# A change to a kernel

A Trainium2 kernel in Tile. Each change is traced through the code before it is run; then its result is given, and at the end why.

## The inputs

From the reference program:

~~~python
D_MODEL = 1024
BATCH = 1
SEQ = 1024
DEPTH = 1
GRID_W = 64
D_MIX = D_MODEL
ATTN_WIDTH = D_MIX // 2
REC_WIDTH = D_MIX - ATTN_WIDTH
HEAD_DIM = 128
N_Q_HEADS = ATTN_WIDTH // HEAD_DIM
N_KV_HEADS = 2
KV_GROUPS = N_Q_HEADS // N_KV_HEADS
ROPE_THETA = 10000.0
ROPE_AXIS_DIM = HEAD_DIM // 2
Q_BLOCK = 128
REC_HEAD_DIM = 128
N_REC_HEADS = REC_WIDTH // REC_HEAD_DIM
REC_CHUNK = 64
D_FF = 2816
EPS = 1e-6
IN_SPLITS = (N_Q_HEADS * HEAD_DIM,
             N_KV_HEADS * HEAD_DIM,
             N_KV_HEADS * HEAD_DIM,
             REC_WIDTH,
             REC_WIDTH,
             REC_WIDTH,
             REC_WIDTH,
             REC_WIDTH)
D_IN_MIX = 512 + 256 + 256 + 5 * 512
kernel_name = "hybrid_gqa_hgrn2_macaron_encoder"
_drawn_inputs = setup_inputs
def setup_inputs(seed: int = 0) -> dict:
    key = jax.random.key(seed)
    ks = jax.random.split(key, 16)
    nrm = lambda k, shape, s: jax.random.normal(k, shape, jnp.float32) * s
    gain = lambda k, shape: 1.0 + 0.02 * jax.random.normal(k, shape, jnp.float32)
    return {
        "x": nrm(ks[0], (BATCH, SEQ, D_MODEL), 1.0),
        "ffn1_norm": gain(ks[1], (DEPTH, D_MODEL)),
        "ffn1_w_in": nrm(ks[2], (DEPTH, D_MODEL, 2 * D_FF), D_MODEL ** -0.5),
        "ffn1_w_out": nrm(ks[3], (DEPTH, D_FF, D_MODEL), D_FF ** -0.5),
        "mix_norm": gain(ks[4], (DEPTH, D_MODEL)),
        "w_in_mix": nrm(ks[5], (DEPTH, D_MODEL, D_IN_MIX), D_MODEL ** -0.5),
        "attn_q_norm": gain(ks[6], (DEPTH, HEAD_DIM)),
        "attn_k_norm": gain(ks[7], (DEPTH, HEAD_DIM)),
        "attn_out_norm": gain(ks[8], (DEPTH, ATTN_WIDTH)),
        "rec_lb_logits": nrm(ks[9], (2, DEPTH + 1, REC_WIDTH), 0.5),
        "rec_out_norm": gain(ks[10], (DEPTH, REC_HEAD_DIM)),
        "w_out_mix": nrm(ks[11], (DEPTH, D_MIX, D_MODEL), D_MIX ** -0.5),
        "ffn2_norm": gain(ks[12], (DEPTH, D_MODEL)),
        "ffn2_w_in": nrm(ks[13], (DEPTH, D_MODEL, 2 * D_FF), D_MODEL ** -0.5),
        "ffn2_w_out": nrm(ks[14], (DEPTH, D_FF, D_MODEL), D_FF ** -0.5),
        "final_norm": gain(ks[15], (DEPTH, D_MODEL)),
    }
def setup_inputs(seed=0):
    import zlib
    import numpy as np
    out = dict(_drawn_inputs(seed))
    spreads = {}
    factors = {'ffn1_norm': 4.564,
     'attn_q_norm': 5.253,
     'attn_k_norm': 5.18,
     'attn_out_norm': 5.48,
     'rec_out_norm': 7.65,
     'ffn2_norm': 8.0,
     'final_norm': 2.865}
    for name, (base, spread) in spreads.items():
        noise = np.random.default_rng([zlib.crc32(name.encode()), seed]).standard_normal(out[name].shape)
        drawn = base * np.exp(spread * noise) if base else spread * noise
        out[name] = __import__('jax').numpy.asarray(drawn.astype(out[name].dtype))
    for name, factor in factors.items():
        out[name] = (out[name] * factor).astype(out[name].dtype)
    return out
~~~

## The kernel

This version passes the check below. Parts that the changes do not touch are left out, as marked.

~~~python
from contextlib import ExitStack
from itertools import count
import numpy as np
import concourse.bacc as _bacc
import concourse.bass as bass
import concourse.tile as tile
from concourse import mybir
from concourse.bass_utils import run_bass_kernel_spmd as _run
from concourse.masks import make_identity
F32 = mybir.dt.float32
F32R = mybir.dt.float32r
I32 = mybir.dt.int32
U8 = mybir.dt.uint8
AF = mybir.ActivationFunctionType
ALU = mybir.AluOpType
AX = mybir.AxisListType
PSUM = bass.MemoryType.PSUM
P = 128
T = 1024
D = 1024
NT = T // P
NK = D // P
DFF = 2816
NF = DFF // P
HD = 128
NQ = 4
NKV = 2
NREC = 4
NCH = T // P
EPS = 1e-6
RS_SCALE = 2.0 ** -28
RS_MAGIC = 0x5F3759DF - (1 << 23) - (1 << 31)
WHOLE = (slice(0, D),)
HALVES = (slice(0, D // 2), slice(D // 2, D))
LEVELS = (1, 2, 4, 8, 16, 32, 64)
C_AQ, C_AK, C_AV = 0, 512, 768
C_RQ, C_RF, C_RB, C_RI, C_RG = 1024, 1536, 2048, 2560, 3072
class Trunk:
    def __init__(self, ctx, tc, io):
        self.tc, self.nc, self.io = tc, tc.nc, io
        nc = self.nc
        pool = lambda name, **kw: ctx.enter_context(tc.tile_pool(name=name, **kw))
        self.const = pool("const", bufs=1)
        self.gpool = pool("gains", bufs=1)
        self.stat = pool("stat", bufs=4)
        self.dpool = pool("scratch", bufs=1, space=bass.MemoryType.DRAM)
        self.ident = self.const.tile([P, P], F32, name="ident")
        make_identity(nc, self.ident)
        self.banks = {}
    def open_psum(self, ctx, prefix, **spec):
        for tag, (bufs, width) in spec.items():
            pool = ctx.enter_context(
                self.tc.tile_pool(name=f"{prefix}_{tag}", bufs=bufs, space=PSUM, reuse_waits="tile")
            )
            self.banks[tag] = (pool, width)
    def ps(self, name, tag="pp"):
        pool, width = self.banks[tag]
        return pool.tile([P, width], F32, name=name, tag=tag)
    def rstd(self, ss, n, width, tag):
        nc = self.nc
        work = self.stat.tile([P, 9, n], F32, name=f"rs_{tag}", tag=f"rs{n}")
# ... lines 62 to 79 left out
        return w
    def split(self, hl, src, lo_engine=None):
        nc = self.nc
        nc.scalar.copy(hl[:, 0, :], src)
        (lo_engine or nc.vector).tensor_sub(hl[:, 1, :], src, hl[:, 0, :].bitcast(F32))
    def gain_row(self, name):
        g = self.gpool.tile([P, D], F32, name=f"g_{name}", tag="gain")
        self.nc.sync.dma_start(g, self.io[name].partition_broadcast(P))
        return g
    def new_h(self, name):
        return [
            [self.hpool.tile([P, NK, 512], F32R, name=f"{name}_{half}_{j}", tag="h") for j in range(2)]
            for half in range(2)
        ]
    def row_rstd(self, x, junk, name, parts=WHOLE):
        n = len(parts)
        ss = self.stat.tile([P, n], F32, name=f"ss_{name}", tag=f"ss{n}")
        for i, cols in enumerate(parts):
            self.nc.scalar.activation(
                junk[:, cols], x[:, cols], AF.Square, accum_out=ss[:, i : i + 1]
            )
        if n == 2:
            self.nc.vector.tensor_add(ss[:, 0:1], ss[:, 0:1], ss[:, 1:2])
        return self.rstd(ss[:, 0:1], 1, D, name)
    def norm_rows(self, x, gain, xn, name, parts=WHOLE, junk=None):
        r = self.row_rstd(x, xn if junk is None else junk, name, parts)
        for cols in parts:
            self.nc.vector.scalar_tensor_tensor(
                out=xn[:, cols], in0=x[:, cols], scalar=r, in1=gain[:, cols],
                op0=ALU.mult, op1=ALU.mult,
            )
    def rows_to_h(self, xn, h, t, name, tag="ph"):
        nc = self.nc
        width = self.banks[tag][1]
        half, c = divmod(t, 4)
        sl = slice(c * P, (c + 1) * P)
        for j in range(D // width):
            pt = self.ps(f"pt_{name}_{t}_{j}", tag)
            n = width // P
            for k in range(n):
                i = (j * n + k) * P
                nc.tensor.transpose(pt[:, k * P : (k + 1) * P], xn[:, i : i + P], self.ident)
            ptv = pt.rearrange("p (k t) -> p k t", t=P)
            hi, lo = (h[half][i][:, j * n : (j + 1) * n, sl] for i in range(2))
            nc.scalar.copy(hi, ptv)
            nc.vector.tensor_sub(lo, ptv, hi.bitcast(F32))
    def load_split(self, src, shape, name, pool=None, tag="whl", lo_engine=None):
        raw = self.wpool.tile([P, 1024], F32, name=f"raw_{name}", tag="raw")
        self.nc.sync.dma_start(raw.rearrange("p (a b) -> p a b", b=shape[1]), src)
        hl = (pool or self.wpool).tile([P, 2, 1024], F32R, name=f"hl_{name}", tag=tag)
        self.split(hl, raw, lo_engine)
        return hl
    def proj_T(self, out, hl, h, half, cols=slice(0, 512)):
        nc = self.nc
        for k in range(NK):
            ks = slice(k * P, (k + 1) * P)
            for i, (a, b) in enumerate(((0, 0), (0, 1), (1, 0))):
                nc.tensor.matmul(
                    out, hl[:, a, ks], h[half][b][:, k, cols],
                    start=(k == 0 and i == 0), stop=(k == NK - 1 and i == 2),
                )
    def bank(self, name):
        return self.ps(name, "u")
    def t_ops(self, T, even, odd, i, name):
        nc = self.nc
        lo, hi = slice(0, 512), slice(512, 1024)
        sums = self.sums
        t1 = sums.tile([P, 512], F32, name=f"t1_{name}_{i}", tag="s")
        t2 = sums.tile([P, 512], F32, name=f"t2_{name}_{i}", tag="s")
        t3 = sums.tile([P, 512], F32, name=f"t3_{name}_{i}", tag="s")
        t4 = sums.tile([P, 512], F32, name=f"t4_{name}_{i}", tag="s")
        srcs = {"B11": even[:, lo], "B21": even[:, hi], "T2": t2, "B22": odd[:, hi],
                "T4": t4, "T3": t3, "T1": t1}
        nc.vector.tensor_sub(t1, odd[:, lo], even[:, lo])
        nc.gpsimd.tensor_sub(t3, odd[:, hi], odd[:, lo])
        nc.vector.tensor_sub(t2, odd[:, hi], t1)
        nc.gpsimd.tensor_sub(t4, t2, even[:, hi])
        for key, src in srcs.items():
            pt = self.bank(f"pt_{name}_{key}_{i}")
            for k in range(4):
                ks = slice(k * P, (k + 1) * P)
                nc.tensor.transpose(pt[:, ks], src[:, ks], self.ident)
            ptv = pt.rearrange("p (k t) -> p k t", t=P)
            h, l = (T[key][:, j, :, i * P : (i + 1) * P] for j in range(2))
            nc.scalar.copy(h, ptv)
            nc.vector.tensor_sub(l, ptv, h.bitcast(F32))
    def ffn_up(self, name, T, act, early, stage):
        nc = self.nc
        w_in = self.io[f"{name}_w_in"].rearrange("(k p) c -> p k c", p=P)
        def weights(f, nm):
            raw = []
            for j in range(2):
                r = self.raw.tile([P, 1024], F32, name=f"raw_in_{nm}_{j}", tag="raw")
                nc.sync.dma_start(
                    r.rearrange("p (a b) -> p a b", b=P),
                    w_in[:, :, j * DFF + f * P : j * DFF + (f + 1) * P],
                )
                raw.append(r)
            a11, a12, a21, a22 = (raw[j][:, k * 512 : (k + 1) * 512] for j in range(2) for k in range(2))
            s1, s2, s3, s4 = (
                self.sums.tile([P, 512], F32, name=f"s{i}_{nm}", tag="s") for i in range(1, 5)
            )
            nc.gpsimd.tensor_add(s1, a21, a22)
            nc.gpsimd.tensor_sub(s2, s1, a11)
            nc.gpsimd.tensor_sub(s3, a11, a21)
            nc.gpsimd.tensor_sub(s4, a12, s2)
            ops = {}
            for key, src in (("A11", a11), ("A12", a12), ("S2", s2), ("A22", a22), ("S3", s3),
                             ("S1", s1), ("S4", s4)):
                hl = self.wop.tile([P, 2, 512], F32R, name=f"hl_in_{nm}_{key}", tag="wop")
                self.split(hl, src)
                ops[key] = hl
            return ops
        def product(ps, A, B, cols, first, last=True):
            for k in range(4):
                ks = slice(k * P, (k + 1) * P)
                for i, (a, b) in enumerate(((0, 0), (0, 1), (1, 0))):
                    nc.tensor.matmul(
                        ps, A[:, a, ks], B[:, b, k, cols],
                        start=(first and k == 0 and i == 0), stop=(k == 3 and i == 2),
                        skip_group_check=True,
                    )
        def unit(f, cols, nm):
            n = cols.stop - cols.start
            A = weights(f, nm)
            tile_ = lambda what: self.cc.tile([P, 512], F32, name=f"{what}_{nm}", tag="c")[:, :n]
            snap_ = lambda what: self.snap.tile([P, 512], F32, name=f"{what}_{nm}", tag="n")[:, :n]
            bk = lambda what: self.bank(f"{what}_{nm}")[:, :n]
            a = bk("pa")
            product(a, A["A11"], T["B11"], cols, True)
            p1 = snap_("p1")
            nc.scalar.copy(p1, a)
            yield
            b = bk("pb")
            product(b, A["A12"], T["B21"], cols, True)
            g0 = tile_("g0")
            nc.vector.tensor_add(g0, b, p1)
            nc.scalar.activation(g0, g0, AF.Silu)
            product(a, A["S2"], T["T2"], cols, False)
            u2 = snap_("u2")
            nc.scalar.copy(u2, a)
            c = bk("pc")
            product(c, A["A22"], T["T4"], cols, True)
            product(a, A["S3"], T["T3"], cols, False)
            u3 = snap_("u3")
            nc.scalar.copy(u3, a)
            up0 = tile_("up0")
            nc.vector.tensor_sub(up0, u3, c)
            nc.vector.tensor_mul(g0, g0, up0)
            av = act[f].rearrange("p (h t) -> p h t", h=2)
            nc.sync.dma_start(av[:, 0, cols], g0)
            d = bk("pd")
            product(d, A["S1"], T["T1"], cols, True)
            up1 = tile_("up1")
            nc.vector.tensor_add(up1, d, u3)
            yield
            product(d, A["S4"], T["B22"], cols, False)
            g1 = tile_("g1")
            nc.vector.tensor_add(g1, d, u2)
            nc.scalar.activation(g1, g1, AF.Silu)
            nc.vector.tensor_mul(g1, g1, up1)
            nc.sync.dma_start(av[:, 1, cols], g1)
            yield
        todo = [(f, slice(g * 256, (g + 1) * 256), g) for g in range(2) for f in range(early)]
        todo += [(f, slice(0, 512), None) for f in range(early, NF)]
        before, staged = None, -1
        for f, cols, g in todo:
            if g is not None and g != staged:
                with self.tc.high_priority():
                    stage(g)
                staged = g
            u = unit(f, cols, f"{name}_{f}_{g}")
            next(u)
            if before:
                next(before)
            next(u)
            before = u
        next(before)
    def ffn_down(self, name, act, load, done, finish=None):
        nc = self.nc
        w_out = self.io[f"{name}_w_out"]
        tail = 4
        def operands(f, g):
            raw = self.raw.tile([P, 1024], F32, name=f"raw_out_{name}_{f}_{g}", tag="raw")
            nc.sync.dma_start(raw, w_out[f * P : (f + 1) * P, :])
            ar = self.ar.tile([P, 2, 256], F32, name=f"raw_act_{name}_{f}_{g}", tag="ar")
            nc.sync.dma_start(
                ar, act[f].rearrange("p (h t) -> p h t", h=2)[:, :, g * 256 : (g + 1) * 256]
            )
            ah = self.ah.tile([P, 2, 512], F32R, name=f"hl_act_{name}_{f}_{g}", tag="ah")
            self.split(ah, ar.rearrange("p h t -> p (h t)"))
            wo = []
            for d in range(2):
                hl = self.wop.tile([P, 2, 512], F32R, name=f"hl_out_{name}_{f}_{g}_{d}", tag="wop")
                self.split(hl, raw[:, d * 512 : (d + 1) * 512])
                wo.append(hl)
            return ah, wo
        def step(f, t, ops, py):
            ah, wo = ops
            o = (t % 2) * 256 + (t % 4) // 2 * P
            for d in range(2):
                for i, (a, b) in enumerate(((0, 0), (0, 1), (1, 0))):
                    nc.tensor.matmul(
                        py[d], ah[:, a, o : o + P], wo[d][:, b, :],
                        start=(f == 0 and i == 0), stop=(f == NF - 1 and i == 2),
                    )
        for g in range(2):
            tiles = range(4 * g, 4 * g + 4)
            py = {t: [self.bank(f"py_{name}_{t}_{d}") for d in range(2)] for t in tiles}
            x = {}
            late = []
            for f in range(NF):
                ops = operands(f, g)
                if f == 2:
                    for t in tiles:
                        x[t] = load(t)
                if f < NF - tail:
                    for t in tiles:
                        step(f, t, ops, py[t])
                else:
                    late.append((f, ops))
            for t in tiles:
                for f, ops in late:
                    step(f, t, ops, py[t])
                for d in range(2):
                    ds = slice(d * 512, (d + 1) * 512)
                    nc.vector.scalar_tensor_tensor(
                        out=x[t][:, ds], in0=py[t][d], scalar=0.5, in1=x[t][:, ds],
                        op0=ALU.mult, op1=ALU.add,
                    )
                done(t, x[t])
        if finish:
            finish()
    def vectors(self, tmp):
        nc, io = self.nc, self.io
        n_lb = 2 * 2 * NREC
        rows = tmp.tile([n_lb + NQ, P], F32, name="rows", tag="x")
        nc.sync.dma_start(rows[:n_lb, :], io["rec_lb_logits"].rearrange("s j (h p) -> (s j h) p", p=P))
        nc.sync.dma_start(rows[n_lb:, :], io["attn_out_norm"].rearrange("(h p) -> h p", p=P))
        pt = self.ps("rows_T", "u")
        n = n_lb + NQ
        nc.tensor.transpose(pt[:, :n], rows, self.ident[:n, :n])
        cols = self.const.tile([P, n], F32, name="cols")
        nc.vector.tensor_copy(cols, pt[:, :n])
        self.attn_gain = cols[:, n_lb:n]
        lg = cols[:, :n_lb].rearrange("p (s j h) -> p s j h", j=2, h=NREC)
        mx = self.const.tile([P, 2, 1, NREC], F32, name="lb_max")
        nc.vector.tensor_max(mx, lg[:, :, 0:1, :], lg[:, :, 1:2, :])
        e = self.const.tile([P, 2, 2, NREC], F32, name="lb_exp")
        for j in range(2):
            nc.vector.tensor_sub(e[:, :, j : j + 1, :], lg[:, :, j : j + 1, :], mx)
        nc.scalar.activation(e, e, AF.Exp)
        den = self.const.tile([P, 2, 1, NREC], F32, name="lb_den")
        nc.vector.tensor_add(den, e[:, :, 0:1, :], e[:, :, 1:2, :])
        nc.vector.reciprocal(den, den)
        self.lb = self.const.tile([P, 2, 1, NREC], F32, name="lb")
        nc.vector.tensor_mul(self.lb, e[:, :, 0:1, :], den)
        self.one_lb = self.const.tile([P, 2, 1, NREC], F32, name="one_lb")
        nc.vector.tensor_scalar(self.one_lb, self.lb, -1.0, 1.0, ALU.mult, ALU.add)
        self.masks = self.const.tile([P, len(LEVELS), P], U8, name="masks")
        mf = tmp.tile([P, len(LEVELS), P], F32, name="masks_f", tag="x")
        nc.sync.dma_start(mf, io["level_masks"].rearrange("l s t -> s l t"))
        nc.vector.tensor_copy(self.masks, mf)
        self.ones = self.const.tile([P, 1], F32, name="ones")
        nc.vector.memset(self.ones, 1.0)
        self.small = {}
        for key in ("attn_q_norm", "attn_k_norm", "rec_out_norm"):
            g = self.const.tile([P, HD], F32, name=f"g_{key}")
            nc.sync.dma_start(g, io[key].partition_broadcast(P))
            self.small[key] = g
        gq = self.small["attn_q_norm"]
        nc.vector.tensor_scalar_mul(gq, gq, HD ** -0.5)
    def scratch(self, name, shape):
        return self.dpool.tile(list(shape), F32, name=f"d_{name}", tag=f"d_{name}")
# ... lines 354 to 356 left out
        hl = [
            self.load_split(w[:, 4 * j : 4 * j + 4, c0 : c0 + 256], (4, 256), f"{name}_w{j}")
            for j in range(2)
        ]
# ... lines 361 to 372 left out
    def rec_proj(self, h, n, pools):
        nc = self.nc
        w = self.io["w_in_mix"].rearrange("(k p) c -> p k c", p=P)
        q = pools["q"].tile([P, T], F32, name=f"rq_{n}", tag="q")
        f = pools["f"].tile([P, 2, T], F32, name=f"rf_{n}", tag="f")
# ... lines 378 to 392 left out
    def hgrn(self, n, q, f, v, pools, out):
# ... lines 394 to 396 left out
        x = pools["x"].tile([P, 3, 2, T], F32, name=f"hx_{n}", tag="x")
        pair = lambda buf, kq: x[:, buf, kq, :].rearrange("p (b two) -> p b two", two=2)
# ... lines 399 to 407 left out
        kd = pools["t4"].tile([P, T], F32, name=f"kd_{n}", tag="t4")
        nc.gpsimd.tensor_add(kd, x[:, 0, 0, :], x[:, 1, 0, :])
        pd = self.ps(f"diag_{n}", "ph")
# ... lines 411 to 413 left out
        a = pools["A"].tile([P, T], F32, name=f"A_{n}", tag="A")
        nc.scalar.copy(a, pd)
        av = a.rearrange("p (c t) -> p c t", t=P)
        tot, cur = f, 0
        rest = x[:, 1]
        for lv, hw in enumerate(LEVELS):
# ... lines 420 to 456 left out
            new = pools["tot"].tile([P, 3, nt], F32, name=f"tot_{n}_{hw}", tag=f"tot{lv % 2}")
# ... lines 458 to 466 left out
        for j, src in enumerate((fk_bq, bk_fq)):
# ... lines 468 to 471 left out
            t = pools["t4"].tile([P, T], F32, name=f"kt_{n}_{j}", tag="t4")
# ... lines 473 to 503 left out
        o = pools["t4"].tile([P, T], F32, name=f"on_{n}", tag="t4")
# ... lines 505 to 508 left out
    def head_norm(self, o, ps, n, gain, name):
        nc = self.nc
        nc.scalar.activation(o, ps, AF.Square)
        ov = o.rearrange("p (c e) -> p c e", e=HD)
        ss = self.stat.tile([P, n], F32, name=f"ss_{name}", tag="ss8")
        nc.vector.tensor_reduce(ss, ov, AX.X, ALU.add)
        r = self.rstd(ss, n, HD, name)
        nc.vector.tensor_mul(
            ov, ps.rearrange("p (c e) -> p c e", e=HD), r.unsqueeze(2).broadcast_to([P, n, HD])
        )
        nc.gpsimd.tensor_mul(ov, ov, gain.unsqueeze(1).broadcast_to([P, n, HD]))
    def mixer_in(self, h, pools, d):
        nc = self.nc
        v = pools["v"].tile([P, NCH, 512], F32, name="v_rec", tag="v")
# ... lines 523 to 528 left out
        def roped(dst, gain, c0, name):
            def evac(half, ps):
                x, xs = (
                    pools["st"].tile([P, T], F32, name=f"{name}{half}_{i}", tag="st") for i in range(2)
                )
                rope = pools["rope"].tile([P, 2, 4, HD], F32, name=f"rope_{name}{half}", tag="rope")
# ... lines 535 to 560 left out
        def plain(dst, c0, func, name):
            def evac(half, ps):
                x = pools["st"].tile([P, 4, 256], F32, name=f"{name}{half}", tag="st")
                nc.scalar.activation(x, ps, func)
                nc.sync.dma_start(
                    dst[half][:, c0 : c0 + 256].rearrange("(t p) c -> p t c", p=P), x
                )
            return evac
        def aq(c):
            self.natural(h, C_AQ + c * 256, f"aq{c}",
                         roped(d["q"], self.small["attn_q_norm"], c * 256, f"aq{c}"))
        def ak():
            self.natural(h, C_AK, "ak", roped(d["k"], self.small["attn_k_norm"], 0, "ak"))
        def av():
            self.natural(h, C_AV, "av", plain(d["v"], 0, AF.Copy, "av"))
        def rg(c):
            self.natural(h, C_RG + c * 256, f"rg{c}", plain(d["g"], c * 256, AF.Silu, f"rg{c}"))
        fill = [[], [lambda: aq(0)], [lambda: aq(1)], [ak], [av, lambda: rg(0), lambda: rg(1)]]
# ... lines 579 to 586 left out
    def attention(self, d, pools, gain2):
        nc, io = self.nc, self.io
        s4 = lambda name, tag: pools[tag].tile([P, 1024], F32, name=name, tag=tag)
        w_out = io["w_out_mix"]
        def out_units(r0, name, lo_engine):
            units = []
            for j in range(4):
                r = r0 + j * P
                src = w_out[r : r + P, :].rearrange("p (a b) -> p a b", b=1024)
                where = (pools["wo"], "wo") if j == 3 else (None, "whl")
                units.append(self.load_split(src, (1, 1024), f"{name}{j}", *where, lo_engine=lo_engine))
            return units
        kT = self.hpool.tile([P, 2, NKV, T], F32R, name="kT", tag="h")
        vt = self.hpool.tile([P, 2, 2, 1024], F32R, name="v_attn", tag="h")
        def k_tile(kv):
            raw = s4(f"kraw{kv}", "xn" if kv else "p")
            for tp in range(4):
                nc.sync.dma_start(
                    raw[:, tp * 256 : (tp + 1) * 256].rearrange("p (t e) -> p t e", e=HD),
                    d["k"][tp][:, kv * HD : (kv + 1) * HD].rearrange("(t p) e -> p t e", p=P),
                )
            pt = self.ps(f"kTp{kv}")
            for t in range(NT):
                nc.tensor.transpose(pt[:, t * P : (t + 1) * P], raw[:, t * P : (t + 1) * P], self.ident)
            self.split(kT[:, :, kv, :], pt)
        def v_tiles():
            for j in range(2):
                raw = s4(f"vraw{j}", "p")
                nc.sync.dma_start(
                    raw.rearrange("p (t c) -> p t c", c=256),
                    d["v"][j].rearrange("(t p) c -> p t c", p=P),
                )
                self.split(vt[:, j], raw)
        def q_tile(tp):
# ... lines 621 to 629 left out
            qT = pools["qT"].tile([P, 2, 1024], F32R, name=f"qT{tp}", tag="qT")
            self.split(qT, pt)
            return qT
        def softmax(tp, n, tt, qT):
# ... lines 634 to 645 left out
            neg_max = self.stat.tile([P, 1], F32, name=f"nmax{nm}", tag="nmax")
            nc.vector.tensor_reduce(neg_max, ps, AX.X, ALU.max, negate=True)
            p = s4(f"p{nm}", "p")
            den = self.stat.tile([P, 1], F32, name=f"den{nm}", tag="den")
            nc.scalar.activation(p, ps, AF.Exp, bias=neg_max, accum_out=den)
            rd = self.stat.tile([P, 1], F32, name=f"rd{nm}", tag="rd")
# ... lines 652 to 655 left out
        def transposed(p, out, tp, n, tt, j):
            pt = self.ps(f"ptp{tp}_{n}_{tt}_{j}", "b")
            for t in range(4):
                i = (j * 4 + t) * P
                nc.tensor.transpose(pt[:, t * P : (t + 1) * P], p[:, i : i + P], self.ident)
            src = pt.rearrange("p (s t) -> p s t", t=P)
            hi, lo = (out[j][:, i, :, tt * P : (tt + 1) * P] for i in range(2))
            nc.scalar.copy(hi, src)
            nc.vector.tensor_sub(lo, src, hi.bitcast(F32))
        def values(tp, n, pT, oT, sq):
# ... lines 666 to 684 left out
            else:
                s1 = pools["sq"].tile([P, 256], F32, name=f"sq{tp}_{n}", tag="sq")
                nc.scalar.activation(s1, ps, AF.Square)
                nc.gpsimd.tensor_add(sq, sq, s1)
        def project(lhs, units, name, evac):
            for dd in range(2):
                ds = slice(dd * 512, (dd + 1) * 512)
                py = self.ps(f"{name}_{dd}", "o")
                for n in range(4):
                    for i, (a, b) in enumerate(((0, 0), (0, 1), (1, 0))):
                        nc.tensor.matmul(
                            py, lhs(a, n), units[n][:, b, ds],
                            start=(n == 0 and i == 0), stop=(n == 3 and i == 2),
                        )
                evac(ds, py)
        def rec_out(t, units):
# ... lines 701 to 713 left out
            rT = pools["rT"].tile([P, 2, 512], F32R, name=f"recT{t}", tag="rT")
# ... lines 715 to 719 left out
            nc.sync.dma_start(d["x2"][t], x1)
        def attn_scale(tp, sq):
            pss = self.ps(f"oss{tp}", "o")
            for tt in range(2):
                nc.tensor.matmul(
                    pss[:, tt : tt + 1], sq[:, tt * P : (tt + 1) * P], self.ones, start=True, stop=True
                )
            return self.rstd(pss[:, 0:2], 2, NQ * HD, f"ao{tp}")
        def attn_out(tp, tt, oT, r, units):
            t = tp * 2 + tt
            x = s4(f"x2_{t}", "xs")
# ... lines 731 to 740 left out
        def to_ffn(t, x):
            xn = pools["xn"].tile([P, D], F32, name=f"xn_n2_{t}", tag="xn")
            self.norm_rows(x, gain2, xn, f"n2_{t}")
            nc.sync.dma_start(d["xn2"][t], xn)
        rec_units = out_units(NQ * HD, "wor", nc.vector)
        seq = [(tp, n, tt) for tp in range(4) for n in range(NQ) for tt in range(2)]
        qT, oT, sq, p, pT, scale = {}, {}, {}, {}, {}, {}
        units, late = None, []
        def stage_a(i):
            tp, n, tt = seq[i]
            if (n, tt) == (0, 0):
                oT[tp] = pools["oT"].tile([P, 2, NQ, 256], F32R, name=f"oT{tp}", tag="oT")
                sq[tp] = pools["sq"].tile([P, 256], F32, name=f"ssq{tp}", tag="ssq")
            return softmax(tp, n, tt, qT[tp])
        def finish_a(i, steps):
            for p[i] in steps:
                pass
# ... lines 758 to 764 left out
        for i, (tp, n, tt) in enumerate(seq):
# ... lines 766 to 770 left out
            if tt == 0:
                pT[i] = [
                    pools["pt"].tile([P, 2, 4, 256], F32R, name=f"pT{tp}_{n}_{j}", tag="pt")
# ... lines 774 to 798 left out
def open_pools(ctx, tc, prefix, **spec):
    return {
        key: ctx.enter_context(tc.tile_pool(name=f"{prefix}_{key}", bufs=bufs, reuse_waits="tile"))
        for key, bufs in spec.items()
    }
def trunk_kernel(tc, io):
    nc = tc.nc
    with ExitStack() as ctx:
# ... lines 807 to 815 left out
        out, x_in = rows(io["out"]), rows(io["x"])
        keys = ("B11", "B21", "T2", "B22", "T4", "T3", "T1")
        def ffn(ctx, name, xn_pair, load, done, d_spec, opened=None, finish=None):
            tile_pool = lambda c, key, bufs: c.enter_context(
                tc.tile_pool(name=f"{name}_{key}", bufs=bufs, reuse_waits="tile")
            )
            k.open_psum(ctx, name, u=(8, 512))
            k.raw, k.wop = tile_pool(ctx, "raw", 5), tile_pool(ctx, "wop", 10)
            with ExitStack() as up:
                k.T, k.sums, k.snap, k.cc = (
                    tile_pool(up, key, n) for key, n in (("T", 7), ("s", 6), ("n", 3), ("c", 4))
                )
                ops = {
                    key: k.T.tile([P, 2, 4, 512], F32R, name=f"{name}_{key}", tag="T") for key in keys
                }
                def stage(g):
                    for i in (2 * g, 2 * g + 1):
                        k.t_ops(ops, *xn_pair(i), i, name)
                k.ffn_up(name, ops, act, 2, stage)
            with ExitStack() as down:
                k.ar, k.ah = tile_pool(down, "ar", 4), tile_pool(down, "ah", 6)
                pools = open_pools(down, tc, f"{name}_d", **d_spec)
                if opened:
                    opened(pools)
                k.ffn_down(name, act, lambda t: load(pools, t), lambda t, x: done(pools, t, x), finish)
        hstack = ExitStack()
        hm, xns = [], {}
        with ExitStack() as c1:
            gain = k.gain_row("ffn1_norm")
            def pair1(i):
                x = []
                for t in (2 * i, 2 * i + 1):
                    xt = k.raw.tile([P, D], F32, name=f"x_{t}", tag="raw")
                    nc.sync.dma_start(xt, x_in[t])
                    x.append(xt)
                for xt, t in zip(x, (2 * i, 2 * i + 1)):
                    junk = k.wop.tile([P, D], F32R, name=f"junk_{t}", tag="wop").bitcast(F32)
                    k.norm_rows(xt, gain, xt, f"n0_{t}", junk=junk)
                return x
            def load1(pools, t):
                xt = pools["x"].tile([P, D], F32, name=f"x0_{t}", tag="x")
                nc.sync.dma_start(xt, x_in[t])
                return xt
            gain_m = []
            def opened1(pools):
                k.hpool = hstack.enter_context(
                    tc.tile_pool(name="hm", bufs=4, side="right", reuse_waits="tile")
                )
                hm.extend(k.new_h("hm"))
                gain_m.append(k.gain_row("mix_norm"))
                k.vectors(pools["x"])
            def done1(pools, t, x):
                nc.sync.dma_start(d["x1"][t], x)
                xns[t] = pools["xn"].tile([P, D], F32, name=f"xn_n1_{t}", tag="xn")
                k.norm_rows(x, gain_m[0], xns[t], f"n1_{t}", HALVES)
                if t >= 4:
                    k.rows_to_h(xns[t - 4], hm, t - 4, "n1", "u")
            def finish1():
                for t in range(4, NT):
                    k.rows_to_h(xns[t], hm, t, "n1", "u")
            ffn(c1, "ffn1", pair1, load1, done1, dict(x=4, xn=5), opened1, finish1)
        with hstack, ExitStack() as c2:
            k.wpool = c2.enter_context(tc.tile_pool(name="w2", bufs=3, reuse_waits="tile"))
            pools = open_pools(c2, tc, "m1", st=2, t4=2, v=1, x=1, A=1, rope=1, tot=1, q=2, f=2)
            k.open_psum(c2, "m1", pp=(2, 1024), ph=(2, 1024))
            k.mixer_in(hm, pools, d)
        with ExitStack() as c3:
            k.wpool = c3.enter_context(tc.tile_pool(name="w3", bufs=3, reuse_waits="tile"))
            k.hpool = c3.enter_context(tc.tile_pool(name="kv", bufs=2, reuse_waits="tile"))
            pools = open_pools(
                c3, tc, "m2", pt=3, qT=1, oT=2, xs=2, wo=1, x1=1, rT=1, rg=2, xn=2, p=3, sq=1
            )
            k.open_psum(c3, "m2", pp=(2, 1024), b=(2, 512), o=(2, 512))
            gain2 = k.gain_row("ffn2_norm")
            k.attention(d, pools, gain2)
        with ExitStack() as c4:
            gain3 = k.gain_row("final_norm")
            def pair2(i):
                x = []
                for t in (2 * i, 2 * i + 1):
                    xt = k.raw.tile([P, D], F32, name=f"xn2_{t}", tag="raw")
                    nc.sync.dma_start(xt, d["xn2"][t])
                    x.append(xt)
                return x
            def load2(pools, t):
                xt = pools["x"].tile([P, D], F32, name=f"x3_{t}", tag="x")
                nc.sync.dma_start(xt, d["x3"][t])
                return xt
            def done2(pools, t, x):
                junk = pools["x"].tile([P, D], F32, name=f"junk2_{t}", tag="junk")
                parts = HALVES if t == NT - 1 else WHOLE
                k.norm_rows(x, gain3, x, f"fin_{t}", parts, junk)
                for cols in parts:
                    nc.sync.dma_start(out[t][:, cols], x[:, cols])
            ffn(c4, "ffn2", pair2, load2, done2, dict(x=8))
_INS = (
# ... lines 912 to 919 left out
    ar = (t // 64).astype(f)[:, None] * inv[None, :].astype(f)
# ... lines 921 to 932 left out
def layout(inputs):
    arrays = {}
    for name in _INS:
        a = np.asarray(inputs[name])
        arrays[name] = np.ascontiguousarray(a if name == "rec_lb_logits" else a[0])
    arrays.update(shape_constants())
    return arrays
def kernel(**inputs):
    nc = _bacc.Bacc("TRN2", target_bir_lowering=False, num_devices=1)
    arrays, io = {}, {}
    for name, a in layout(inputs).items():
        arrays[f"in_{name}"] = a
        io[name] = nc.dram_tensor(
            f"in_{name}", a.shape, mybir.dt.from_np(a.dtype), kind="ExternalInput"
        ).ap()
    io["out"] = nc.dram_tensor("out_x", (T, D), F32, kind="ExternalOutput").ap()
# ... lines 949 to 953 left out
~~~

## The check

Each version is built for the chip and then run in the instruction-level simulator with its race detector on. The run must end, and the outputs must be finite and agree with the reference within bounds. A version can fail by a data race, a semaphore race, a deadlock, NaN or inf, wrong values, a read of memory that it has not written, or a refusal by the build. The simulator fills memory that was never written with NaN and refuses most reads of bytes that still belong to an earlier tile. Tile gives a tile its slot at its first write; tiles of one tag take their slots in the order in which the code first writes them, while other ready work may be reordered; a deadlock over slots is found when the kernel is built.

## Change 1, to the kernel above

~~~diff
--- before.py
+++ after.py
@@ -140,115 +140,164 @@
                 )
     def bank(self, name):
         return self.ps(name, "u")
-    def t_ops(self, T, even, odd, i, name):
-        nc = self.nc
-        lo, hi = slice(0, 512), slice(512, 1024)
-        sums = self.sums
-        t1 = sums.tile([P, 512], F32, name=f"t1_{name}_{i}", tag="s")
-        t2 = sums.tile([P, 512], F32, name=f"t2_{name}_{i}", tag="s")
-        t3 = sums.tile([P, 512], F32, name=f"t3_{name}_{i}", tag="s")
-        t4 = sums.tile([P, 512], F32, name=f"t4_{name}_{i}", tag="s")
-        srcs = {"B11": even[:, lo], "B21": even[:, hi], "T2": t2, "B22": odd[:, hi],
-                "T4": t4, "T3": t3, "T1": t1}
-        nc.vector.tensor_sub(t1, odd[:, lo], even[:, lo])
-        nc.gpsimd.tensor_sub(t3, odd[:, hi], odd[:, lo])
-        nc.vector.tensor_sub(t2, odd[:, hi], t1)
-        nc.gpsimd.tensor_sub(t4, t2, even[:, hi])
-        for key, src in srcs.items():
-            pt = self.bank(f"pt_{name}_{key}_{i}")
-            for k in range(4):
-                ks = slice(k * P, (k + 1) * P)
-                nc.tensor.transpose(pt[:, ks], src[:, ks], self.ident)
-            ptv = pt.rearrange("p (k t) -> p k t", t=P)
-            h, l = (T[key][:, j, :, i * P : (i + 1) * P] for j in range(2))
-            nc.scalar.copy(h, ptv)
-            nc.vector.tensor_sub(l, ptv, h.bitcast(F32))
-    def ffn_up(self, name, T, act, early, stage):
+    def h_op(self, dst, src, i, name):
+        nc = self.nc
+        pt = self.bank(f"pt_{name}_{i}")
+        for k in range(4):
+            ks = slice(k * P, (k + 1) * P)
+            nc.tensor.transpose(pt[:, ks], src[:, ks], self.ident)
+        ptv = pt.rearrange("p (k t) -> p k t", t=P)
+        hi, lo = (dst[:, j, :, i * P : (i + 1) * P] for j in range(2))
+        nc.scalar.copy(hi, ptv)
+        nc.vector.tensor_sub(lo, ptv, hi.bitcast(F32))
+    def ffn_up(self, name, pair, act):
         nc = self.nc
         w_in = self.io[f"{name}_w_in"].rearrange("(k p) c -> p k c", p=P)
-        def weights(f, nm):
+        lower, upper = slice(0, 512), slice(512, 1024)
+        t1s = self.scratch(f"t1_{name}", (4 * P, 512))
+        early = 2
+        T = {}
+        def op(key):
+            if key not in T:
+                T[key] = self.T.tile([P, 2, 4, 512], F32R, name=f"{name}_{key}", tag="T")
+            return T[key]
+        def blocks(i):
+            even, odd = pair(i)
+            for key, src in (("B11", even[:, lower]), ("B21", even[:, upper]),
+                             ("B12", odd[:, lower]), ("B22", odd[:, upper])):
+                self.h_op(op(key), src, i, f"{name}_{key}")
+            return even, odd
+        def sums(i, even, odd):
+            t1, t2, t3, t4 = (
+                self.sums.tile([P, 512], F32, name=f"t{j}_{name}_{i}", tag="s") for j in range(1, 5)
+            )
+            nc.vector.tensor_sub(t1, odd[:, lower], even[:, lower])
+            nc.gpsimd.tensor_sub(t3, odd[:, upper], odd[:, lower])
+            nc.vector.tensor_sub(t2, odd[:, upper], t1)
+            nc.gpsimd.tensor_sub(t4, t2, even[:, upper])
+            nc.sync.dma_start(t1s[i * P : (i + 1) * P, :], t1)
+            for key, src in (("T2", t2), ("T4", t4), ("T3", t3)):
+                self.h_op(op(key), src, i, f"{name}_{key}")
+        def last_sum(i):
+            t1 = self.sums.tile([P, 512], F32, name=f"t1b_{name}_{i}", tag="s")
+            nc.sync.dma_start(t1, t1s[i * P : (i + 1) * P, :])
+            self.h_op(op("T1"), t1, i, f"{name}_T1")
+        def raw_weights(f):
             raw = []
             for j in range(2):
-                r = self.raw.tile([P, 1024], F32, name=f"raw_in_{nm}_{j}", tag="raw")
+                r = self.raw.tile([P, 1024], F32, name=f"raw_in_{name}_{f}_{j}", tag="raw")
                 nc.sync.dma_start(
                     r.rearrange("p (a b) -> p a b", b=P),
                     w_in[:, :, j * DFF + f * P : j * DFF + (f + 1) * P],
                 )
                 raw.append(r)
-            a11, a12, a21, a22 = (raw[j][:, k * 512 : (k + 1) * 512] for j in range(2) for k in range(2))
+            return [raw[j][:, k * 512 : (k + 1) * 512] for j in range(2) for k in range(2)]
+        def weight_op(f, key, src, lo_engine=None):
+            hl = self.wop.tile([P, 2, 512], F32R, name=f"hl_in_{name}_{f}_{key}", tag="wop")
+            self.split(hl, src, lo_engine)
+            return hl
+        def weights(f):
+            a11, a12, a21, a22 = raw_weights(f)
             s1, s2, s3, s4 = (
-                self.sums.tile([P, 512], F32, name=f"s{i}_{nm}", tag="s") for i in range(1, 5)
+                self.sums.tile([P, 512], F32, name=f"s{i}_{name}_{f}", tag="s") for i in range(1, 5)
             )
             nc.gpsimd.tensor_add(s1, a21, a22)
             nc.gpsimd.tensor_sub(s2, s1, a11)
             nc.gpsimd.tensor_sub(s3, a11, a21)
             nc.gpsimd.tensor_sub(s4, a12, s2)
-            ops = {}
-            for key, src in (("A11", a11), ("A12", a12), ("S2", s2), ("A22", a22), ("S3", s3),
-                             ("S1", s1), ("S4", s4)):
-                hl = self.wop.tile([P, 2, 512], F32R, name=f"hl_in_{nm}_{key}", tag="wop")
-                self.split(hl, src)
-                ops[key] = hl
-            return ops
-        def product(ps, A, B, cols, first, last=True):
+            return {
+                key: weight_op(f, key, src)
+                for key, src in (("A11", a11), ("A12", a12), ("S2", s2), ("A22", a22), ("S3", s3),
+                                 ("S1", s1), ("S4", s4))
+            }
+        def result(what, nm):
+            return self.cc.tile([P, 512], F32, name=f"{what}_{name}_{nm}", tag="c")
+        def plain(f, g, A):
+            cols = slice(g * 256, (g + 1) * 256)
+            ps = [self.bank(f"pp{j}_{name}_{f}_{g}") for j in range(2)]
+            for odd in ((0, 1) if g == 0 else (1, 0)):
+                B = [op(key) for key in (("B12", "B22") if odd else ("B11", "B21"))]
+                for j in range(2):
+                    for k in range(NK):
+                        ks = slice((k % 4) * P, (k % 4 + 1) * P)
+                        for i, (a, b) in enumerate(((0, 0), (0, 1), (1, 0))):
+                            nc.tensor.matmul(
+                                ps[j][:, odd * 256 : (odd + 1) * 256],
+                                A[2 * j + k // 4][:, a, ks], B[k // 4][:, b, k % 4, cols],
+                                start=(k == 0 and i == 0), stop=(k == NK - 1 and i == 2),
+                            )
+            sg = result("sg", f"{f}_{g}")
+            nc.scalar.activation(sg, ps[0], AF.Silu)
+            nc.vector.tensor_mul(sg, sg, ps[1])
+            nc.sync.dma_start(
+                act[f].rearrange("p (h t) -> p h t", h=2)[:, :, cols],
+                sg.rearrange("p (h t) -> p h t", h=2),
+            )
+        def product(ps, A, key, first):
             for k in range(4):
                 ks = slice(k * P, (k + 1) * P)
                 for i, (a, b) in enumerate(((0, 0), (0, 1), (1, 0))):
                     nc.tensor.matmul(
-                        ps, A[:, a, ks], B[:, b, k, cols],
+                        ps, A[:, a, ks], T[key][:, b, k, :],
                         start=(first and k == 0 and i == 0), stop=(k == 3 and i == 2),
                         skip_group_check=True,
                     )
-        def unit(f, cols, nm):
-            n = cols.stop - cols.start
-            A = weights(f, nm)
-            tile_ = lambda what: self.cc.tile([P, 512], F32, name=f"{what}_{nm}", tag="c")[:, :n]
-            snap_ = lambda what: self.snap.tile([P, 512], F32, name=f"{what}_{nm}", tag="n")[:, :n]
-            bk = lambda what: self.bank(f"{what}_{nm}")[:, :n]
-            a = bk("pa")
-            product(a, A["A11"], T["B11"], cols, True)
-            p1 = snap_("p1")
+        def unit(f):
+            A = weights(f)
+            snap = lambda what: self.snap.tile([P, 512], F32, name=f"{what}_{name}_{f}", tag="n")
+            bank = lambda what: self.bank(f"{what}_{name}_{f}")
+            av = act[f].rearrange("p (h t) -> p h t", h=2)
+            a = bank("pa")
+            product(a, A["A11"], "B11", True)
+            p1 = snap("p1")
             nc.scalar.copy(p1, a)
             yield
-            b = bk("pb")
-            product(b, A["A12"], T["B21"], cols, True)
-            g0 = tile_("g0")
+            b = bank("pb")
+            product(b, A["A12"], "B21", True)
+            g0 = result("g0", f)
             nc.vector.tensor_add(g0, b, p1)
             nc.scalar.activation(g0, g0, AF.Silu)
-            product(a, A["S2"], T["T2"], cols, False)
-            u2 = snap_("u2")
+            product(a, A["S2"], "T2", False)
+            u2 = snap("u2")
             nc.scalar.copy(u2, a)
-            c = bk("pc")
-            product(c, A["A22"], T["T4"], cols, True)
-            product(a, A["S3"], T["T3"], cols, False)
-            u3 = snap_("u3")
+            c = bank("pc")
+            product(c, A["A22"], "T4", True)
+            product(a, A["S3"], "T3", False)
+            u3 = snap("u3")
             nc.scalar.copy(u3, a)
-            up0 = tile_("up0")
+            up0 = result("up0", f)
             nc.vector.tensor_sub(up0, u3, c)
             nc.vector.tensor_mul(g0, g0, up0)
-            av = act[f].rearrange("p (h t) -> p h t", h=2)
-            nc.sync.dma_start(av[:, 0, cols], g0)
-            d = bk("pd")
-            product(d, A["S1"], T["T1"], cols, True)
-            up1 = tile_("up1")
+            nc.sync.dma_start(av[:, 0, :], g0)
+            d = bank("pd")
+            product(d, A["S1"], "T1", True)
+            up1 = result("up1", f)
             nc.vector.tensor_add(up1, d, u3)
             yield
-            product(d, A["S4"], T["B22"], cols, False)
-            g1 = tile_("g1")
+            product(d, A["S4"], "B22", False)
+            g1 = result("g1", f)
             nc.vector.tensor_add(g1, d, u2)
             nc.scalar.activation(g1, g1, AF.Silu)
             nc.vector.tensor_mul(g1, g1, up1)
-            nc.sync.dma_start(av[:, 1, cols], g1)
+            nc.sync.dma_start(av[:, 1, :], g1)
             yield
-        todo = [(f, slice(g * 256, (g + 1) * 256), g) for g in range(2) for f in range(early)]
-        todo += [(f, slice(0, 512), None) for f in range(early, NF)]
-        before, staged = None, -1
-        for f, cols, g in todo:
-            if g is not None and g != staged:
-                with self.tc.high_priority():
-                    stage(g)
-                staged = g
-            u = unit(f, cols, f"{name}_{f}_{g}")
+        A = {}
+        for g in range(2):
+            with self.tc.high_priority():
+                tiles = [blocks(i) for i in (2 * g, 2 * g + 1)]
+            for f in range(early):
+                if g == 0:
+                    A[f] = [
+                        weight_op(f, f"A{i}", src, nc.gpsimd) for i, src in enumerate(raw_weights(f))
+                    ]
+                plain(f, g, A[f])
+            for i in range(2):
+                sums(2 * g + i, *tiles[i])
+        for i in range(4):
+            last_sum(i)
+        before = None
+        for f in range(early, NF):
+            u = unit(f)
             next(u)
             if before:
                 next(before)
@@ -258,9 +307,9 @@
     def ffn_down(self, name, act, load, done, finish=None):
         nc = self.nc
         w_out = self.io[f"{name}_w_out"]
-        tail = 4
+        tail = 2
         def operands(f, g):
-            raw = self.raw.tile([P, 1024], F32, name=f"raw_out_{name}_{f}_{g}", tag="raw")
+            raw = self.draw.tile([P, 1024], F32, name=f"raw_out_{name}_{f}_{g}", tag="raw")
             nc.sync.dma_start(raw, w_out[f * P : (f + 1) * P, :])
             ar = self.ar.tile([P, 2, 256], F32, name=f"raw_act_{name}_{f}_{g}", tag="ar")
             nc.sync.dma_start(
@@ -270,7 +319,7 @@
             self.split(ah, ar.rearrange("p h t -> p (h t)"))
             wo = []
             for d in range(2):
-                hl = self.wop.tile([P, 2, 512], F32R, name=f"hl_out_{name}_{f}_{g}_{d}", tag="wop")
+                hl = self.wo.tile([P, 2, 512], F32R, name=f"hl_out_{name}_{f}_{g}_{d}", tag="wo")
                 self.split(hl, raw[:, d * 512 : (d + 1) * 512])
                 wo.append(hl)
             return ah, wo
@@ -816,24 +865,21 @@
         out, x_in = rows(io["out"]), rows(io["x"])
         keys = ("B11", "B21", "T2", "B22", "T4", "T3", "T1")
         def ffn(ctx, name, xn_pair, load, done, d_spec, opened=None, finish=None):
-            tile_pool = lambda c, key, bufs: c.enter_context(
-                tc.tile_pool(name=f"{name}_{key}", bufs=bufs, reuse_waits="tile")
-            )
+            def sbuf(c, key, bufs, **kw):
+                return c.enter_context(
+                    tc.tile_pool(name=f"{name}_{key}", bufs=bufs, reuse_waits="tile", **kw)
+                )
             k.open_psum(ctx, name, u=(8, 512))
-            k.raw, k.wop = tile_pool(ctx, "raw", 5), tile_pool(ctx, "wop", 10)
             with ExitStack() as up:
-                k.T, k.sums, k.snap, k.cc = (
-                    tile_pool(up, key, n) for key, n in (("T", 7), ("s", 6), ("n", 3), ("c", 4))
-                )
-                ops = {
-                    key: k.T.tile([P, 2, 4, 512], F32R, name=f"{name}_{key}", tag="T") for key in keys
-                }
-                def stage(g):
-                    for i in (2 * g, 2 * g + 1):
-                        k.t_ops(ops, *xn_pair(i), i, name)
-                k.ffn_up(name, ops, act, 2, stage)
+                k.raw, k.wop, k.T, k.sums, k.snap, k.cc = (
+                    sbuf(up, key, n)
+                    for key, n in (("raw", 7), ("wop", 9), ("T", 7), ("s", 4), ("n", 3), ("c", 4))
+                )
+                k.ffn_up(name, xn_pair, act)
             with ExitStack() as down:
-                k.ar, k.ah = tile_pool(down, "ar", 4), tile_pool(down, "ah", 6)
+                k.draw, k.ar, k.wo, k.ah = (
+                    sbuf(down, key, n) for key, n in (("draw", 3), ("ar", 3), ("wo", 7), ("ah", 4))
+                )
                 pools = open_pools(down, tc, f"{name}_d", **d_spec)
                 if opened:
                     opened(pools)
@@ -849,7 +895,7 @@
                     nc.sync.dma_start(xt, x_in[t])
                     x.append(xt)
                 for xt, t in zip(x, (2 * i, 2 * i + 1)):
-                    junk = k.wop.tile([P, D], F32R, name=f"junk_{t}", tag="wop").bitcast(F32)
+                    junk = k.T.tile([P, 4 * D], F32R, name=f"junk_{t}", tag="T").bitcast(F32)
                     k.norm_rows(xt, gain, xt, f"n0_{t}", junk=junk)
                 return x
             def load1(pools, t):
@@ -862,6 +908,9 @@
                     tc.tile_pool(name="hm", bufs=4, side="right", reuse_waits="tile")
                 )
                 hm.extend(k.new_h("hm"))
+                k.wpool = hstack.enter_context(
+                    tc.tile_pool(name="w2", bufs=3, side="right", reuse_waits="tile")
+                )
                 gain_m.append(k.gain_row("mix_norm"))
                 k.vectors(pools["x"])
             def done1(pools, t, x):
@@ -875,16 +924,14 @@
                     k.rows_to_h(xns[t], hm, t, "n1", "u")
             ffn(c1, "ffn1", pair1, load1, done1, dict(x=4, xn=5), opened1, finish1)
         with hstack, ExitStack() as c2:
-            k.wpool = c2.enter_context(tc.tile_pool(name="w2", bufs=3, reuse_waits="tile"))
             pools = open_pools(c2, tc, "m1", st=2, t4=2, v=1, x=1, A=1, rope=1, tot=1, q=2, f=2)
             k.open_psum(c2, "m1", pp=(2, 1024), ph=(2, 1024))
             k.mixer_in(hm, pools, d)
         with ExitStack() as c3:
+            pools = open_pools(c3, tc, "m2", rg=2, x1=1, rT=1, xn=1)
+            k.hpool = c3.enter_context(tc.tile_pool(name="kv", bufs=2, reuse_waits="tile"))
+            pools |= open_pools(c3, tc, "m2", p=3, pt=3, qT=1, sq=1, xs=2, wo=1, oT=2)
             k.wpool = c3.enter_context(tc.tile_pool(name="w3", bufs=3, reuse_waits="tile"))
-            k.hpool = c3.enter_context(tc.tile_pool(name="kv", bufs=2, reuse_waits="tile"))
-            pools = open_pools(
-                c3, tc, "m2", pt=3, qT=1, oT=2, xs=2, wo=1, x1=1, rT=1, rg=2, xn=2, p=3, sq=1
-            )
             k.open_psum(c3, "m2", pp=(2, 1024), b=(2, 512), o=(2, 512))
             gain2 = k.gain_row("ffn2_norm")
             k.attention(d, pools, gain2)
~~~

### Trace

1. The hunks, in order.
 - `t_ops` becomes `h_op`: one source, one bank of tag "u", four transposes, and a hi/lo split into `dst`.
 - `ffn_up` creates T tiles lazily through `op(key)`. Keys are B11, B21, B12, B22, T2, T4, T3, T1. `t1` goes through the DRAM scratch `t1s`.
 - The first two f use `plain` (ordinary products, 8 weight operands kept over both g). The rest use `unit(f)` at full width.
 - `ffn_down`: `tail` 4 to 2, with new pools `draw` (3) and `wo` (7).
 - `ffn`: up pools are raw 7, wop 9, T 7, s 4, n 3, c 4. Down pools are draw 3, ar 3, wo 7, ah 4.
 - `pair1`: junk moves from tag "wop" to `k.T.tile([P, 4 * D], ...)`, tag "T".
 - `opened1`: `w2` opens on the right in `hstack`. In the m2 phase the pools are reordered and xn drops from 2 to 1.

2. Shapes of `h_op`. `src` is 512 columns, so `pt` is filled by four 128-column transposes. `dst[:, j, :, i*P:(i+1)*P]` is [P, 4, 128], which matches `ptv`. For i = 0..3 the four calls fill all 512 token columns. The junk tile has 4096 elements, the same 16 KiB as [2, 4, 512], and only `junk[:, 0:1024]` is written. The shapes agree.

3. Does `plain` break an accumulation group? For g=0, `odd` 0 runs to stop on bank `ps[j]` before `odd` 1 starts in the other 256 columns. The Trainium skill's PSUM page says `first_mm` clears the bank's written bits and leaves the data. The finished half receives no more accumulation, so its sums survive. For g=1 the halves run (1, 0), with the same result. `A[2 * j + k // 4]` selects a11, a12 for j=0 and a21, a22 for j=1; `B[k // 4]` selects the lower and upper D halves. The algebra is correct, and Silu(ps0)*ps1 is stored to both halves of `act[f]`.

4. Do `raw` and `wop` hold? For g=0, `raw` holds x_0..x_3, then two tiles for f=0 and two for f=1. That is 8 requests on 7 slots, and the last waits for the f=0 splits, which need only `wop` slots. `wop` holds 8 plain operands out of 9. Later, unit f+1 makes 7 operands while unit f still needs S4: 8 live of 9. Both close.

5. Up-phase space: 7·4 + 9·4 + 7·16 + 4·2 + 3·2 + 4·2 = 198 KiB. Before: 20 + 40 + 112 + 12 + 6 + 8 = 198 KiB. The total is unchanged in bytes (202752), and the constants around it do not change. Down phase of ffn1, new: 12 + 6 + 28 + 16 = 62, x and xn 16 + 20, hm 64, w2 (3·4 + 3·8) 36, again 198 KiB. It fits wherever the up phase fits.

6. Tag "T" on 7 slots, first trips. `blocks(0)` calls `pair1(0)`: junk_0 and junk_1 are first written by the Square activations. B11, B21, B12, B22 follow. `blocks(1)` writes junk_2 and junk_3. Four B tiles plus at most three junk slots are in use, and each junk is released after its Square. No stall here.

7. Still g=0: `plain(0, 0)` and `plain(1, 0)` read the B tiles without ending them, since g=1 writes columns 256..511 of the same tiles. Then `sums(0, ...)` calls `self.h_op(op(key), ...)` for T2, T4, T3, and each is first written here. Live in "T": B11, B21, B12, B22, T2, T4, T3, which is 7 of 7.

8. g=1: `blocks(2)` calls `pair1(2)`, whose junk_4 is the next tile of tag "T" in the code. Which of the seven can free a slot first?
 - B11 and B21 are read by `plain(f, 1)` and by every unit.
 - B22 is read in `plain` and by the last product of every unit.
 - T2, T4, T3 receive columns 256..511 in `sums(2)` and `sums(3)` and are then read by the units.
 - B12 has the shortest life. Its last readers are the `plain(1, 1)` matmuls.

9. Does `plain(1, 1)` depend on junk_4? It reads columns 256..511 of the B tiles, written by `blocks(2)` and `blocks(3)`. `blocks(2)` transposes the normalised x_4, which needs `row_rstd`; that takes its sum from the same activation that writes junk_4. So junk_4 needs B12's release, B12's release needs `plain(1, 1)`, and `plain(1, 1)` needs junk_4's activation. The cycle is closed.

10. Can `with self.tc.high_priority()` put junk_4 ahead of T2? Priority may move other ready work, but tiles of one tag are first written in code order. T2, T4 and T3 precede junk_4 in the code (`sums` of g=0 before `blocks` of g=1), so they take their slots first. Before the change, junk sat in "wop" and tag "T" had exactly 7 tiles, so no such wait existed. Only if priority could break the order within a tag would the cycle vanish; nothing printed supports that.

11. T1 as the eighth operand: `last_sum(0)` comes after `plain(1, 1)`, so it would take B12's slot. The `t1s` write and read are DRAM accesses tracked by Tile. ffn2 has no junk in `pair2`, so its T tag would run cleanly; the trouble is in ffn1 only.

12. Remaining places. `weight_op(..., nc.gpsimd)` reads and writes SBUF only, which is legal for that engine. Down phase: `tail` = 2 keeps 2 late sets, 4 `wo` tiles of 7 and 2 `ah` of 4; eight `py` banks fill "u" as before, and the step order on each of them is unchanged. `keys` is left unused, which is harmless. The m2 phase with xn=1 serialises `kraw1` and the `xn_n2` tiles; `rec_out` and `attn_out` are partly left out, so no finding rests there.

13. Weighing: the one fault is the slot cycle on tag "T" in ffn1. It is independent of timing, given the order within the tag, and is met when the kernel is built. The forecast is a deadlock at junk_4.

Verdict before the run: it deadlocks (chance of passing: 14 in 100).

### Result

The version deadlocked.

~~~text
DeadlockException: Deadlock detected!
Tile g_mix_norm_3835 (needed by I-3836, InstDMACopy from kernel.py::87) is waiting for a slot of tag 'gain' of pool 'gains' (bufs=1); all of that tag's slots are held by g_ffn1_norm_113.
Tile hl_in_ffn1_2_A12_996 (needed by I-997, InstTensorCopy from kernel.py::83) is waiting for a slot of tag 'wop' of pool 'ffn1_wop' (bufs=9); all of that tag's slots are held by hl_in_ffn1_0_A0_265, hl_in_ffn1_0_A1_268, hl_in_ffn1_0_A2_271, hl_in_ffn1_0_A3_274, hl_in_ffn1_1_A0_383, hl_in_ffn1_1_A1_386, hl_in_ffn1_1_A2_389, hl_in_ffn1_1_A3_392, hl_in_ffn1_2_A11_993.
Tile junk_4_564 (needed by I-566, InstActivation from kernel.py::98) is waiting for a slot of tag 'T' of pool 'ffn1_T' (bufs=7); all of that tag's slots are held by ffn1_B11_169, ffn1_B12_185, ffn1_B21_177, ffn1_B22_193, ffn1_T2_506, ffn1_T3_522, ffn1_T4_514.
Tile raw_in_ffn1_3_1_1107 (needed by I-1108, InstDMACopy from kernel.py::189) is waiting for a slot of tag 'raw' of pool 'ffn1_raw' (bufs=7); all of that tag's slots are held by raw_in_ffn1_2_0_981, raw_in_ffn1_2_1_983, raw_in_ffn1_3_0_1105, x_4_560, x_5_562, x_6_620, x_7_622.
If the tiles on a line above must be live at the same time, raise bufs= for their tag or give some of them another tag.
  line 996, in kernel: with tile.TileContext(nc, schedule_with_timeline_sim=True) as tc:
~~~

## Trying a fix

Step 9 found this cycle: `junk_4_564` needs one of 7 "T" slots, all held by B11, B12, B21, B22, T2, T3, T4. The wop, raw and gain lines follow from it. `junk` must leave "T"; "wop" has 9 slots and keeps only 8 plain operands.

~~~diff
--- before.py
+++ after.py
@@ -896,5 +896,5 @@
                     x.append(xt)
                 for xt, t in zip(x, (2 * i, 2 * i + 1)):
-                    junk = k.T.tile([P, 4 * D], F32R, name=f"junk_{t}", tag="T").bitcast(F32)
+                    junk = k.wop.tile([P, D], F32R, name=f"junk_{t}", tag="wop").bitcast(F32)
                     k.norm_rows(xt, gain, xt, f"n0_{t}", junk=junk)
                 return x
~~~

In "wop", junk_0 to junk_3 precede the eight plain operands; junk_4 to junk_7 take turns in the ninth slot, each freed by its Square. "T" then keeps seven tiles until B12 ends and T1 follows. Slot sizes stay 4 KiB, so no space total grows. The main risk is a second fault hidden behind this one, likely in the m2 phase with xn=1, where lines are left out. Chance of passing: 77 in 100.

The patched version passed the check.

The check passes, so `junk` in "wop" cures the slot cycle, and no second fault shows, `xn=1` included; the patched version was not run on a chip. It gives up the change's move of `junk` to "T", and junk_4 to junk_7 share one slot. "keeps only 8 plain operands" holds for junk_4; the message's ninth holder is A11 of unit 2, which the code writes after junk_7. `pair2` needs no mending.

## Why change 1 failed

Tiles of one tag take their slots in the order of their first writes in the code, and a slot comes free only when its holder has had its last use. A wait for a release that depends on the waiting tile itself can never end. The order comes from the check's terms. Before the change, `junk` lived in "wop", and "T" had exactly as many tiles as slots, so nothing in "T" waited.

On a chip. The build stops while the instructions are being ordered, so no program exists and nothing reaches a chip.

The trace in hindsight. The cause is the one found; steps 7 to 9 decide it. Step 10 rested on the stated order within a tag; the message, naming T2, T3 and T4 as holders while `junk_4` waits, settles that `high_priority()` did not break it. The recounts hold: 198 KiB for the up pools before and after, eight "raw" requests on seven slots, eight "wop" operands on nine. Step 12 leaves the m2 phase with xn=1 undecided because lines are left out; the patched version keeps that setting and passes.

To carry over. When a short-lived temporary is moved into a tag of long-lived operands, list every tile of that tag live at each of its requests, including ones created lazily in between, and, where they hold all of the tag's slots, check whether at least one of them can be released without the temporary itself.
